# A change to a kernel

A Trainium2 kernel in raw Bass. Each change is traced through the code before it is run; then its result is given, and at the end why.

## The inputs

From the reference program:

~~~python
D_MODEL = 2048
BATCH = 1
SEQ = 256
DEPTH = 1
N_META = 16
BLOCK = 128
PAD = BLOCK - N_META
EPS = 1e-6
NEG = -1e30
FOX_HEADS = 8
FOX_HEAD_DIM = D_MODEL // 16
FOX_WIDTH = FOX_HEADS * FOX_HEAD_DIM
CONV_CH = D_MODEL // 2
CONV_K = 3
GLA_HEADS = 4
GLA_DK = D_MODEL // 16
GLA_DV = D_MODEL // 8
GLA_RANK = 16
GLA_TAU = 16.0
D_FF = D_MODEL * 11 // 4
MLP_CONV_K = 3
SPLIT_SIZES = (FOX_WIDTH, FOX_WIDTH, FOX_WIDTH, FOX_HEADS,
               CONV_CH, CONV_CH, CONV_CH,
               GLA_HEADS * GLA_DK, GLA_HEADS * GLA_DK, GLA_HEADS * GLA_DV, GLA_HEADS * GLA_DV, GLA_RANK,
               D_MODEL, D_MODEL, D_MODEL)
N_IN = sum(SPLIT_SIZES)
SPLIT_POINTS = tuple(sum(SPLIT_SIZES[:i + 1]) for i in range(len(SPLIT_SIZES) - 1))
FOX_F_START = 3 * FOX_WIDTH
kernel_name = 'hybrid_fox_shortconv_gla_block'
_drawn_inputs = setup_inputs
def setup_inputs(seed: int = 0) -> dict:
    key = jax.random.key(seed)
    ks = jax.random.split(key, 20)
    def nrm(k, shape, scale):
        return jax.random.normal(k, shape, jnp.float32) * scale
    w_in = nrm(ks[3], (DEPTH, D_MODEL, N_IN), D_MODEL ** -0.5)
    w_in = w_in.at[:, :, FOX_F_START:FOX_F_START + FOX_HEADS].multiply(0.1)
    return {
        'x': nrm(ks[0], (BATCH, SEQ, D_MODEL), 1.0),
        'meta_tokens': nrm(ks[1], (N_META, D_MODEL), 1.0),
        'norm1_g': 1.0 + nrm(ks[2], (DEPTH, D_MODEL), 0.1),
        'w_in': w_in,
        'fox_b_f': 3.0 + nrm(ks[4], (DEPTH, FOX_HEADS), 0.1),
        'gate_b': nrm(ks[5], (DEPTH, 3 * D_MODEL), 0.01),
        'conv_w': nrm(ks[6], (DEPTH, CONV_K, CONV_CH), CONV_K ** -0.5),
        'gla_w_g2': nrm(ks[7], (DEPTH, GLA_RANK, GLA_HEADS * GLA_DK), GLA_RANK ** -0.5),
        'gla_b_g': nrm(ks[8], (DEPTH, GLA_HEADS * GLA_DK), 0.1),
        'gla_norm_g': 1.0 + nrm(ks[9], (DEPTH, GLA_HEADS * GLA_DV), 0.1),
        'w_a_o': nrm(ks[10], (DEPTH, FOX_WIDTH, D_MODEL), FOX_WIDTH ** -0.5),
        'w_b_o': nrm(ks[11], (DEPTH, CONV_CH, D_MODEL), CONV_CH ** -0.5),
        'w_c_o': nrm(ks[12], (DEPTH, GLA_HEADS * GLA_DV, D_MODEL), (GLA_HEADS * GLA_DV) ** -0.5),
        'w_o': nrm(ks[13], (DEPTH, D_MODEL, D_MODEL), D_MODEL ** -0.5),
        'norm2_g': 1.0 + nrm(ks[14], (DEPTH, D_MODEL), 0.1),
        'w_up': nrm(ks[15], (DEPTH, D_MODEL, 2 * D_FF), D_MODEL ** -0.5),
        'mlp_conv_w': nrm(ks[16], (DEPTH, MLP_CONV_K, 2 * D_FF), MLP_CONV_K ** -0.5),
        'w_down': nrm(ks[17], (DEPTH, D_FF, D_MODEL), D_FF ** -0.5),
        'final_norm_g': 1.0 + nrm(ks[18], (D_MODEL,), 0.1),
    }
def setup_inputs(seed=0):
    import zlib
    import numpy as np
    out = dict(_drawn_inputs(seed))
    spreads = {}
    factors = {'fox_b_f': 50.656, 'gate_b': 24.155, 'gla_b_g': 4.522}
    for name, (base, spread) in spreads.items():
        noise = np.random.default_rng([zlib.crc32(name.encode()), seed]).standard_normal(out[name].shape)
        drawn = base * np.exp(spread * noise) if base else spread * noise
        out[name] = __import__('jax').numpy.asarray(drawn.astype(out[name].dtype))
    for name, factor in factors.items():
        out[name] = (out[name] * factor).astype(out[name].dtype)
    return out
~~~

## The kernel

This version passes the check below. Parts that the changes do not touch are left out, as marked.

~~~python
from contextlib import ExitStack
import concourse.bass as bass
from concourse import mybir
ALU = mybir.AluOpType
ACT = mybir.ActivationFunctionType
F32 = mybir.dt.float32
F32R = mybir.dt.float32r
AX_X = mybir.AxisListType.X
P = 128
EPS = 1e-6
NEG = -1e30
SLOTS = 4
LOOK = 3
KJ = 4
COLS = 256
DCOLS = 512
DAT, DPAD = 4, 128
class Phase:
    def __init__(self, prev, trips, segments, double=()):
        self.trips, self.n = trips, sum(segments)
        self.parts = [2 if m in double else 1 for m in range(len(segments))]
        self.base = prev.base + prev.trips * prev.n if prev else SLOTS
        self.land0 = [prev.land0[s] + prev.trips * prev.uses[s] for s in range(SLOTS)] if prev else [0] * SLOTS
        last = min(segments[-1], prev.segments[-1]) if prev else SLOTS
        self.segments = segments
        self.place = [(m, s) for m, length in enumerate(segments) for s in range(length)]
        self.back = [last if m == 0 else segments[m - 1] for m, _ in self.place]
        self.uses = [sum(n for n, length in zip(self.parts, segments) if length > s) for s in range(SLOTS)]
    def wrap(self, i, q):
        return (i, q) if q < self.n else (i + 1, q - self.n)
    def slot(self, q):
        return self.place[q % self.n][1]
    def panel(self, i, q):
        return i * self.n + (self.base + q)
    def before(self, i, q):
        return self.panel(i, q) - self.back[q % self.n] + 1
    def landed(self, i, q):
        i, q = self.wrap(i, q)
        m, s = self.place[q]
        loads = sum(n for n, length in zip(self.parts[:m + 1], self.segments) if length > s)
        return (i * self.uses[s]) * 16 + 16 * (self.land0[s] + loads)
def hybrid_layer(nc, x, meta_tokens, norm1_g, w_in, fox_b_f, gate_b, conv_w, gla_w_g2, gla_b_g,
                 gla_norm_g, w_a_o, w_b_o, w_c_o, w_o, norm2_g, w_up, mlp_conv_w, w_down,
                 final_norm_g, out):
    _, SEQ, D = x.shape
    META = meta_tokens.shape[0]
    T = META + SEQ
    KT = D // P
    FH = fox_b_f.shape[1]
    CONV_K, CH = conv_w.shape[1:]
    FW = w_a_o.shape[1]
    RANK, GK = gla_w_g2.shape[1:]
    GH = GK // P
    GV = w_c_o.shape[1]
    DFF = w_down.shape[1]
    FT = DFF // P
    BKT = FW // P
    Q0 = META - (CONV_K - 1)
    NQ = T - Q0
    QM = META - Q0
    C0 = Q0 - (CONV_K - 1)
    NC = T - C0
    QW = Q0 - C0
    SB = 4
    LEVELS = (64, 32, 16, 8, 4)
    LV = len(LEVELS)
    LEVEL_AT = (2 * P, 0, 3 * P, 4 * P, 5 * P)
    META_AT = 6 * P
    NA, NB = 4 * P, 2 * P + 2 * META
    NSB = T // SB
    DV = GV // GH
    assert META == 4 * SB and SEQ == 2 * P and FW == CH == GV == 8 * P and DV == 2 * P and CONV_K == 3
    FOX_Q = 0
    FOX_K = FOX_Q + FW
    FOX_V = FOX_K + FW
    FOX_F = FOX_V + FW
    SC_B = FOX_F + FH
    SC_C = SC_B + CH
    SC_H = SC_C + CH
    GLA_Q = SC_H + CH
    GLA_K = GLA_Q + GK
    GLA_V = GLA_K + GK
    GLA_R = GLA_V + GV
    GLA_LR = GLA_R + GV
    GATES = GLA_LR + RANK
    NWC, XC = 32, 256
    BR = Phase(None, GH, [4] * 9, double=(3,))
    GT = Phase(BR, D // COLS, [4, 4, 4, 3, 3])
    WO = Phase(GT, D // COLS // 2, [4, 4])
    UP = Phase(WO, DFF // COLS, [4, 4])
    DN = Phase(UP, D // DCOLS // 2, [4] * 11)
    BLK = 32
    VTOK_DMAS = (P // BLK) * (1 + P // BLK)
    GV_DMAS = VTOK_DMAS
    PT_DMAS = (P // BLK) * (2 + P // BLK)
    DK = KJ * COLS // DCOLS
    DQ = FT // DK
    BR_SET, BR_PER = (0, 0), (4, 4)
    SCQ, MXQ = 12, 24
    FS = T // 2
    NCV = CONV_K * CH // P
    GT_SET = tuple(BR_SET[s] + BR.trips * BR_PER[s] for s in range(2))
    WO_SET = tuple(GT_SET[s] + GT.trips * 3 for s in range(2))
    UP_SET = tuple(WO_SET[s] + WO.trips for s in range(2))
    DN_SET = tuple(UP_SET[s] + UP.trips for s in range(2))
    with ExitStack() as ctx:
        def sem(name):
            return ctx.enter_context(nc.semaphore(name))
        keep = ExitStack()
        def sb(name, shape, dt=F32, scope=None):
            return (scope or keep).enter_context(nc.sbuf_tensor(name, shape, dt))
        ps = ctx.enter_context(nc.psum_tensor("ps", [P, 8, 512], F32))
        AUX = [ps[:, 4 + b, :] for b in range(4)]
        ZB = [ps[:, 0, :], AUX[1], ps[:, 1, :], AUX[3]]
        def pset(s, n):
            return ps[:, 4:7:2, 0:n] if s == 2 else ps[:, 2 * s:2 * s + 2, 0:n]
        raw = sb("raw", [P, SLOTS, KJ * COLS])
        hi_all = sb("hi", [P, DPAD + SLOTS * KJ * COLS], F32R)
        hi = hi_all[:, DPAD:].rearrange("p (s n) -> p s n", s=SLOTS)
        lo_all = sb("lo", [P, DPAD + SLOTS * KJ * COLS], F32R)
        lo = lo_all[:, DPAD:].rearrange("p (s n) -> p s n", s=SLOTS)
        hT = sb("hT", [P, KT, T])
        par = sb("par", [P, 2 * KT + 3 * KT + 8 + GH])
        cvw = sb("cvw", [P, CONV_K, CH // P])
        mcw = sb("mcw", [P, CONV_K, 2 * FT])
        N2, GB, GN, BG = KT, 2 * KT, 5 * KT, 5 * KT + 8
        NPAR = BG + GH
        ident = sb("ident", [P, P])
        ones = sb("ones", [P, P])
        var = sb("var", [P, T])
        newt = sb("newt", [P, T])
        rinv = newt
        rstd = sb("rstd", [P, T])
        rs1 = sb("rs1", [P, T])
        sqsum = rs1
        g1 = sb("g1", [P, KT])
        warm = sb("warm", [P, 1])
        tokst = sb("tokst", [P, 4, 2])
        bf = sb("bf", [FH, 1])
        xn_scope = ExitStack()
        xh = sb("xh", [P, KT, T], F32R, xn_scope)
        xl = sb("xl", [P, KT, T], F32R, xn_scope)
        pro = ExitStack()
        xa = sb("xa", [P, XC], F32, pro)
# ... lines 145 to 166 left out
        crow_dram = nc.dram_tensor("crow_dram", [FH, T], F32, kind="Internal").ap()
# ... lines 168 to 209 left out
        NTRI = NSB * (SB * (SB + 1) // 2)
# ... lines 211 to 241 left out
        NG = D // DCOLS
        HC = DCOLS // 2
        H2T_DMAS = 2 * (P // BLK) ** 2
        ybuf = hT[:].rearrange("p k t -> p (k t)")[:, 0:NG * 2 * DCOLS].rearrange("p (g b n) -> p g b n", g=NG, b=2)
        gf = sb("gf", [P, NG, DCOLS])
        sq3 = sb("sq3", [P, 2, DCOLS])
        ysq = sb("ysq", [P, 2, NG + 1])
        ysum = sb("ysum", [P, 2, 2])
        landed = [sem(f"landed{s}") for s in range(SLOTS)]
        hi_ready = sem("hi_ready")
        lo_ready = sem("lo_ready")
        panel_used = sem("panel_used")
# ... lines 254 to 277 left out
        tri_sub, off_sub, tri_exp, off_exp = sem("tri_sub"), sem("off_sub"), sem("tri_exp"), sem("off_exp")
        off_abs, off_masked = sem("off_abs"), sem("off_masked")
        kd_ready, off_ready, tri_ready, qe_ready = sem("kd_ready"), sem("off_ready"), sem("tri_ready"), sem("qe_ready")
        gvb_ready, gvt_in = sem("gvb_ready"), sem("gvt_in")
        off_ps, tri_ps, st0_ps, st1_ps = sem("off_ps"), sem("tri_ps"), sem("st0_ps"), sem("st1_ps")
        st0_ready, st1_ready, att_ready, go_ps, go_copied = (sem(n) for n in ("st0_ready", "st1_ready", "att_ready", "go_ps", "go_copied"))
        gsq_sum = sem("gsq_sum")
        gstat_ps, gstat_inv, gstat_root = sem("gstat_ps"), sem("gstat_inv"), sem("gstat_root")
        crow_out, crep_in, cmask_step, cmask_ready, fvb_ready, vtok_in, score_ps = sem("crow_out"), sem("crep_in"), sem("cmask_step"), sem("cmask_ready"), sem("fvb_ready"), sem("vtok_in"), sem("score_ps")
        smax_ready, p_exp, p_ready, ptb_ready, pt_in, pv_ps = (sem(n) for n in ("smax_ready", "p_exp", "p_ready", "ptb_ready", "pt_in", "pv_ps"))
        r_silu, oc_full, oc_hi, oa_hi, oa_lo, ob_full, ob_hi, bo_lo = (sem(n) for n in ("r_silu", "oc_full", "oc_hi", "oa_hi", "oa_lo", "ob_full", "ob_hi", "bo_lo"))
        mix_full, mix_hi, mix_lo = sem("mix_full"), sem("mix_hi"), sem("mix_lo")
        h2_hi, h2_lo, h2_squared, h2sq_sum = (sem(n) for n in ("h2_hi", "h2_lo", "h2_squared", "h2sq_sum"))
        r2_ps, r2_step, r2_inv, r2_root = sem("r2_ps"), sem("r2_step"), sem("r2_inv"), sem("r2_root")
        gate_conv, gate_silu, act_full, act_hi, act_lo = (sem(n) for n in ("gate_conv", "gate_silu", "act_full", "act_hi_ok", "act_lo_ok"))
        gf_in, h2b_ready, h2t_in, y_squared, y_gained = (sem(n) for n in ("gf_in", "h2b_ready", "h2t_in", "y_squared", "y_gained"))
        fst_inv, fst_root, fst_ready, y_scaled, y_scaled_act, y_out = (
            sem(n) for n in ("fst_inv", "fst_root", "fst_ready", "y_scaled", "y_scaled_act", "y_out"))
        last_ps, last_sum, last_squared, most_ps, most_sum = (sem(n) for n in ("last_ps", "last_sum", "last_squared", "most_ps", "most_sum"))
        def panel(buf, s):
            return buf[:, s, :].rearrange("p (j n) -> p j n", j=KJ)
        def wide(buf, s):
            return buf[:, s, :].rearrange("p (j n) -> p j n", n=DCOLS)
        def part(ph, i, q, buf):
            at = DPAD + ph.slot(q) * KJ * COLS - (DAT if ph is DN and i * DN.n + q >= SLOTS else 0)
            return buf[:, at:at + KJ * COLS]
        def streamed(i, q, buf):
            return part(DN, i, q, buf).rearrange("p (j n) -> p j n", n=DCOLS)
        def store(eng, g, b):
            eng.dma_start(out[0, b * P:(b + 1) * P, g * DCOLS:(g + 1) * DCOLS], ybuf[:, g, b, :]).then_inc(y_out, 16)
        def tiles(buf, s, j, n):
            return buf[:, s, j * COLS + n * P:j * COLS + (n + 1) * P]
        tri_at = [NSB * sum(SB - u for u in range(r)) for r in range(SB)]
        def tri_r(r):
            return tri[:, tri_at[r]:tri_at[r] + NSB * (SB - r)].rearrange("p (i t) -> p i t", i=NSB)
        def subs(row):
            return row.rearrange("p (i t) -> p i t", t=SB)
        def halves(row, level):
            both = row.rearrange("p (i t) -> p i t", t=2 * level)
            return both[:, :, 0:level], both[:, :, level:2 * level]
        def chunks(row):
            return row[:, META:T].rearrange("p (c t) -> p c t", c=2)
        def attention_parts(h):
            return ((sc[:, h, 0:T], P, 0), (sc[:, h, T:T + META + P], P, 1), (sch[0:QM, h, 0:META], QM, 2))
        wi = w_in[0]
        block = ctx.enter_context(nc.Block())
        @block.sync
        def _(sp):
            def load_input(c):
                cols = slice(c * KJ * P, (c + 1) * KJ * P)
                sp.dma_start(xb[:, :, cols], x[0, :, cols].rearrange("(b p) n -> p b n", p=P)).then_inc(x_in[c], 16)
            load_input(0)
            sp.dma_start(prow[0:KT, 4, :], norm1_g[0].rearrange("(a b) -> a b", b=P)).then_inc(g1_in, 16)
            sp.dma_start(xa[:], meta_tokens.rearrange("m (c n) -> c m n", n=XC)).then_inc(xa_in, 16)
            def load(ph, i, q, w, k0, col):
                sp.wait_ge(lo_ready, ph.before(i, q))
                if k0 == 0:
                    sp.sem_inc(sp_turn, 1)
                s = ph.slot(q)
                sp.dma_start(panel(raw, s), w[k0 * P:(k0 + KJ) * P, bass.ds(col, COLS)].rearrange("(j p) n -> p j n", p=P)
                             ).then_inc(landed[s], 16)
            def branch_panels(i, p_, col):
                for q in range(4):
                    if i + p_ == 0 and q:
                        load_input(q)
                    load(BR, i, 4 * p_ + q, wi, q * KJ, i * COLS + col)
            for i in range(BR.trips):
                for p_, col in enumerate((SC_C, SC_H, SC_B)):
                    branch_panels(i, p_, col)
                    if i + p_ == 0:
                        for at, src, rows in ((N2, norm2_g[0], KT),
                                              (GB, gate_b[0], 3 * KT), (GN, gla_norm_g[0], 8), (BG, gla_b_g[0], GH)):
                            sp.dma_start(prow[at:at + rows, 0, :], src.rearrange("(a b) -> a b", b=P)).then_inc(par_in, 16)
                        sp.dma_start(prow[0:CONV_K * CH // P, 1, :],
                                     conv_w[0].rearrange("k (a b) -> (k a) b", b=P)).then_inc(par_in, 16)
# ... lines 353 to 356 left out
                for q in range(4):
                    sp.wait_ge(lo_ready, BR.before(i, 12 + q))
                    s = BR.slot(12 + q)
                    for n, col in enumerate((GLA_Q, GLA_K)):
                        sp.dma_start(panel(raw, s)[:, :, n * P:(n + 1) * P],
                                     wi[q * KJ * P:(q + 1) * KJ * P, bass.ds(i * P + col, P)]
                                     .rearrange("(j p) n -> p j n", p=P)).then_inc(landed[s], 16)
                for p_, col in enumerate((GLA_V, FOX_V, FOX_K, FOX_Q, GLA_R)):
# ... lines 365 to 378 left out
            for i in range(DN.trips):
                for q in range(DN.n):
                    sp.wait_ge(lo_ready, DN.before(i, q))
                    k0, g = (q % DQ) * DK, 2 * i + q // DQ
                    if q % DQ == 0:
# ... lines 384 to 395 left out
        def _(pool):
# ... lines 397 to 405 left out
            def blocks(row, c, width):
                return row.rearrange("p (c i t) -> p c i t", c=c, t=width)
# ... lines 408 to 447 left out
            for i in range(BR.trips):
# ... lines 449 to 466 left out
                for fb in range(P // BLK):
                    own = slice(fb * BLK, (fb + 1) * BLK)
                    nc.gpsimd.dma_start(vtok0[0:META, :, own], fvm[fb * BLK:fb * BLK + META, :, :]).then_inc(vtok_in, 16)
                    for tb in range(P // BLK):
# ... lines 471 to 476 left out
                for h in range(2):
                    for rows, at, keys, own in parts:
                        ins = nc.gpsimd.tensor_scalar(cmask[0:rows, h, at:at + keys], crep[0:rows, h, 0:keys], -1.0,
                                                      own[0:rows, 2 * i + h:2 * i + h + 1], ALU.mult, ALU.add)
                ins.then_inc(cmask_step, 1)
                pool.wait_ge(cmask_step, i + 1)
                for h in range(2):
                    for rows, at, keys, base in ((P, META + P, P, 0), (P, T + META, P, 0), (QM, T + META + P, META, Q0)):
                        part = cmask[0:rows, h, at:at + keys]
                        ins = nc.gpsimd.affine_select(out=part, in_=part, compare_op=ALU.is_ge, fill=NEG, base=base,
                                                      pattern=[[-1, keys]], channel_multiplier=1)
                ins.then_inc(cmask_ready, 1)
                pool.wait_ge(ptb_ready, i + 1)
                six = [t.rearrange("p h (n x) -> p (h n) x", x=P) for t in (pt[:], ptb)]
                for qb in range(P // BLK):
                    rows, at = slice(qb * BLK, (qb + 1) * BLK), QM + qb * BLK
                    for c in range(2):
                        nc.gpsimd.dma_start(pt0[0:META, :, at + c * P:at + c * P + BLK],
                                            ptm[qb * BLK:qb * BLK + META, :, c, :]).then_inc(pt_in, 16)
                    for kb in range(P // BLK):
                        keys = slice(kb * BLK, (kb + 1) * BLK)
                        nc.gpsimd.dma_start(six[0][keys, :, rows], six[1][rows, :, keys]).then_inc(pt_in, 16)
            for g in range(NG):
                pool.wait_ge(h2b_ready, 4 * g + 4)
                for b in range(2):
                    for fb in range(P // BLK):
                        for tb in range(P // BLK):
                            at = b * P + tb * BLK
                            rows = ybuf[tb * BLK:(tb + 1) * BLK, g, b, :].rearrange("p (n f) -> p n f", f=P)
                            nc.gpsimd.dma_start(rows[:, :, fb * BLK:(fb + 1) * BLK],
                                                h2b[fb * BLK:(fb + 1) * BLK, :, at:at + BLK]).then_inc(h2t_in, 16)
            pool.wait_ge(gf_in, 16)
            for g in range(NG - 1):
                pool.wait_ge(y_squared, 2 * g + 2)
                nc.gpsimd.tensor_tensor(ybuf[:, g], ybuf[:, g], gf[:, g].unsqueeze(1).broadcast_to([P, 2, DCOLS]),
                                        ALU.mult).then_inc(y_gained, 1)
        @block.scalar
        def _(act):
            def round_panel(ph, i, q):
                s = ph.slot(q)
                act.wait_ge(landed[s], ph.landed(i, q))
                act.wait_ge(panel_used, ph.before(i, q))
                nc.scalar.copy(part(ph, i, q, hi_all), raw[:, s, :]).then_inc(hi_ready, 1)
            def pair_done(ph, i, q):
                act.wait_ge(panel_used, ph.panel(i, q) + 1)
            act.sem_inc(hi_ready, SLOTS)
            act.wait_ge(const_set, 3)
            nc.scalar.activation(warm[:], ones[:, 0:1], ACT.Sqrt)
            def square_input(b):
                act.wait_ge(x_squared, b + 1)
                nc.scalar.activation(xsq[:], xb[:, b, :], ACT.Square, accum_out=ssq[:, b:b + 1]).then_inc(x_squared, 1)
            def copy_input(c):
                act.wait_ge(xt_ps, 2 * c + 1)
                nc.scalar.copy(hT[:, 4 * c:4 * c + 2, META:T], AUX[2 * c % 4].rearrange("p (k t) -> p k t", k=2)
                               ).then_inc(xt_copied, 1)
            def round_input(pair):
                act.wait_ge(xt_odd_copied if pair % 2 else xt_copied, pair // 2 + 1)
                for kt in (2 * pair, 2 * pair + 1):
                    ins = nc.scalar.activation(xh[:, kt, :], hT[:, kt, :], ACT.Copy, scale=g1[:, kt:kt + 1])
                ins.then_inc(xg_hi, 1)
            copy_input(0)
            act.wait_ge(g1_ps, 1)
            nc.scalar.copy(g1[:], ps[:, 2, 0:KT]).then_inc(g1_ok, 1)
            act.wait_ge(g1_ok, 1)
            act.wait_ge(xa_copied, 1)
            for c in range(4):
                if c:
# ... lines 544 to 552 left out
            def first_branch(q):
# ... lines 554 to 558 left out
                if q == 5:
                    act.wait_ge(par_t, 1)
                    nc.scalar.copy(par[:, N2:], AUX[0][:, N2:NPAR])
                    nc.scalar.copy(cvw[:].rearrange("p k a -> p (k a)"), AUX[0][:, NPAR:NPAR + NCV])
                    nc.scalar.copy(mcw[:].rearrange("p k a -> p (k a)"), AUX[0][:, NPAR + NCV:NPAR + NCV + CONV_K * 2 * FT]
                                   ).then_inc(par_ok, 1)
                    act.wait_ge(par_ok, 1)
# ... lines 566 to 583 left out
            def mixers(i, q):
# ... lines 585 to 601 left out
                if q == 15:
                    act.wait_ge(st0_ps, i + 1)
                    nc.scalar.copy(state[:, 0, :], AUX[3][:, 0:DV]).then_inc(st0_ready, 1)
                if q == 17:
                    act.wait_ge(go_ps, i + 1)
# ... lines 607 to 614 left out
                if i == 0 and q == 5:
                    act.wait_ge(ctok_ps, 1)
                    nc.scalar.copy(ctok[:].rearrange("p b h -> p (b h)"), AUX[3][:, 0:2 * FH])
                    nc.scalar.copy(ctok0[:], AUX[3][0:QM, 2 * FH:3 * FH]).then_inc(ctok_copied, 1)
                if q in (22, 23):
                    h = q - 22
# ... lines 621 to 628 left out
                if q == 28:
                    act.wait_ge(oc_full, i + 1)
                    nc.scalar.copy(bo_h[:, 2, bass.ds(i * 2, 2), Q0:T], sil[:]).then_inc(oc_hi, 1)
                if q == 35:
                    act.wait_ge(pv_ps, i + 1)
# ... lines 634 to 636 left out
            for i in range(BR.trips):
                for q in range(BR.n):
# ... lines 639 to 646 left out
                    if q == SCQ - 1:
                        act.wait_ge(ob_full, i + 1)
                        nc.scalar.copy(bo_h[:, 1, bass.ds(i * 2, 2), Q0:T], cy).then_inc(ob_hi, 1)
            def gate_trip(i, first):
                for q in range(GT.n):
# ... lines 652 to 663 left out
                    if q == GT.n - 1:
                        act.wait_ge(mix_full, i + 1)
                        nc.scalar.copy(mix_h[:, bass.ds(i * 2, 2), Q0:T], mixf[:]).then_inc(mix_hi, 1)
            gate_trip(0, True)
            with act.Fori(1, GT.trips) as i:
# ... lines 669 to 681 left out
            def up_trip(i, first):
                for q in range(UP.n):
                    round_panel(UP, i, q + LOOK)
                    if first and q == 1:
                        act.wait_ge(r2_inv, 1)
                        nc.scalar.activation(rstd[:, 0:NQ], rinv[:, 0:NQ], ACT.Sqrt).then_inc(r2_root, 1)
                    if q == 5:
                        act.wait_ge(gate_conv, i + 1)
                        nc.scalar.activation(yg[:], yg[:], ACT.Silu).then_inc(gate_silu, 1)
                    if q == UP.n - 1:
                        act.wait_ge(act_full, i + 1)
                        nc.scalar.copy(act_h[:, bass.ds(i * 2, 2), :], yu[:]).then_inc(act_hi, 1)
            up_trip(0, True)
            with act.Fori(1, UP.trips) as i:
                up_trip(i, False)
            def down_trip(i):
                for q in range(DN.n):
                    if not (i == DN.trips - 1 and q + LOOK >= DN.n):
                        round_panel(DN, i, q + LOOK)
                    g = 2 * i + q // DQ
                    if i == DN.trips - 1 and q == 2:
                        nc.scalar.activation(warm[:], ones[:, 0:1], ACT.Sqrt)
                    if q % DQ == DQ - 1 and g < NG - 1:
                        for b in range(2):
                            act.wait_ge(set_free[g % 2], DN_SET[g % 2] + 2 * (g // 2) + b + 1)
                            nc.scalar.activation(sq3[:, b, :], ybuf[:, g, b, :], ACT.Square,
                                                 accum_out=ysq[:, b, g:g + 1]).then_inc(y_squared, 1)
            for i in range(DN.trips):
                down_trip(i)
            def square_last(b, part):
                act.wait_ge(last_sum, b + part + 1)
                cols = slice(0, DCOLS) if b == 0 else slice(part * HC, (part + 1) * HC)
                nc.scalar.activation(sq3[:, b, cols], ybuf[:, NG - 1, b, cols], ACT.Square,
                                     accum_out=ysq[:, b, NG - 1 + part:NG + part]).then_inc(last_squared, 1)
            def root_last(b):
                act.wait_ge(fst_inv, b + 1)
                nc.scalar.activation(tokst[:, 2, b:b + 1], tokst[:, 1, b:b + 1], ACT.Sqrt, scale=-1.0).then_inc(fst_root, 1)
            def scale_rows(g, b):
                nc.scalar.activation(ybuf[:, g, b, :], ybuf[:, g, b, :], ACT.Copy, scale=tokst[:, 2, b:b + 1]).then_inc(y_scaled_act, 1)
# ... lines 721 to 731 left out
            for n, g in enumerate((1, 2)):
                scale_rows(g, 1)
                act.wait_ge(y_scaled_act, n + 2)
                store(act, g, 1)
        @block.vector
        def _(dve):
            chain = [0, 0, 0]
            def link(ins):
                chain[2] += 1
                ins.then_inc(vec, 1)
            def linked(i):
                dve.wait_ge(vec, i * chain[1] + (chain[0] + chain[2]))
            def trip(per):
                chain[1], chain[2] = per, 0
            def trips_done(trips):
                assert chain[1] == chain[2], chain
                chain[0] += trips * chain[1]
                chain[1] = chain[2] = 0
            def straight_done():
                chain[0] += chain[2]
                chain[2] = 0
            def split_panel(ph, i, q):
                s = ph.slot(q)
                dve.wait_ge(hi_ready, ph.panel(i, q) + 1)
                nc.vector.tensor_tensor(part(ph, i, q, lo_all), raw[:, s, :], part(ph, i, q, hi_all).bitcast(F32),
                                        ALU.subtract).then_inc(lo_ready, 1)
            def pair_done(ph, i, q):
                dve.wait_ge(panel_used, ph.panel(i, q) + 1)
            def root_step(i, n):
                link(nc.vector.tensor_tensor(newt[:, 0:n], rstd[:, 0:n], rstd[:, 0:n], ALU.mult))
                linked(i)
                link(nc.vector.scalar_tensor_tensor(out=newt[:, 0:n], in0=newt[:, 0:n], scalar=-0.5, in1=var[:, 0:n],
                                                    op0=ALU.mult, op1=ALU.mult))
                linked(i)
                link(nc.vector.scalar_tensor_tensor(out=rstd[:, 0:n], in0=newt[:, 0:n], scalar=1.5, in1=rstd[:, 0:n],
                                                    op0=ALU.add, op1=ALU.mult))
                linked(i)
            def evacuate(dst, ph, i, q, st, n, a=0):
                pair_done(ph, i, q)
                r = rs1[:, a:a + n].unsqueeze(1).broadcast_to([P, 2, n])
                acc = pset(st, NC)[:, :, QW:] if n == NQ else pset(st, n)
                nc.vector.tensor_tensor(dst, acc, r, ALU.mult).then_inc(set_free[st], 1)
            dve.sem_inc(lo_ready, SLOTS)
            trip(0)
            nc.vector.memset(var[:, 0:P], 0.0).then_inc(warm_set, 1)
            dve.wait_ge(const_set, 2)
            nc.vector.tensor_reduce(fsel[:], ident[:].rearrange("p (j r) -> p r j", r=NWC)[:, 0:FH, :], AX_X, ALU.add).then_inc(sel_ready, 1)
            nc.vector.tensor_reduce(msel[:], ident[:].rearrange("p (c m) -> p m c", m=META), AX_X, ALU.add).then_inc(sel_ready, 1)
            nc.vector.memset(sst[:], 1.0)
# ... lines 781 to 786 left out
            for n in range(2):
                ins = nc.vector.tensor_copy(hT[:, n:KT:2, 0:META],
                                            ps[:, 1, n * P:(n + 1) * P].rearrange("p (c m) -> p c m", m=META))
            ins.then_inc(xa_copied, 1)
            def split_input(pair):
                dve.wait_ge(xg_hi, pair + 1)
                for kt in (2 * pair, 2 * pair + 1):
                    ins = nc.vector.scalar_tensor_tensor(out=xl[:, kt, :], in0=hT[:, kt, :], scalar=g1[:, kt:kt + 1],
                                                         in1=xh[:, kt, :].bitcast(F32), op0=ALU.mult, op1=ALU.subtract)
                ins.then_inc(xg_lo, 1)
            for c in range(4):
# ... lines 798 to 803 left out
                if c == 1:
                    dve.wait_ge(msum_ps, 1)
                    link(nc.vector.tensor_copy(sst[0:META, 3, 2:3], ps[0:META, 3, 0:1]))
            def first_branch(q):
                if q == 2:
# ... lines 809 to 857 left out
            def mixers(i, q):
# ... lines 859 to 946 left out
                if q in (21, 22):
                    h = q - 21
                    S = AUX[1 + 2 * h]
# ... lines 950 to 1101 left out
            with dve.Fori(0, WO.trips) as i:
                for q in range(WO.n):
                    split_panel(WO, i, q + LOOK)
                    if q % 4 == 3:
                        pair = q // 4
                        at = bass.ds(i * 4 + 2 * pair, 2)
                        pair_done(WO, i, q)
                        nc.vector.tensor_tensor(hT[:, at, Q0:T], hT[:, at, Q0:T], pset(pair, NC)[:, :, QW:], ALU.add).then_inc(set_free[pair], 1)
                        dve.wait_ge(h2_squared, i * 2 + (pair + 1))
                        for n in range(2):
# ... lines 1112 to 1120 left out
            def up_trip(i, first, group=None):
                trip(5)
                for q in range(UP.n):
# ... lines 1124 to 1146 left out
                    if q % 4 == 3:
# ... lines 1148 to 1150 left out
                        nc.vector.tensor_tensor(uu[:], pset(half, NC)[:, :, QW:], rstd[:, 0:NQ].unsqueeze(1).broadcast_to([P, 2, NQ]),
                                                ALU.mult).then_inc(set_free[half], 1)
                        dve.wait_ge(set_free[half], i + (UP_SET[half] + 1))
                        for k in range(CONV_K):
                            for n in range(2):
# ... lines 1156 to 1191 left out
            for i in range(DN.trips):
                down_trip(i)
            def add_last(b, part):
                dve.wait_ge(last_ps, b + part + 1)
                cols = slice(0, DCOLS) if b == 0 else slice(part * HC, (part + 1) * HC)
                own = ybuf[:, NG - 1, b, cols]
                acc = ps[:, 2 * ((NG - 1) % 2) + b, :] if b == 0 else AUX[part][:, 0:HC]
                nc.vector.tensor_tensor(own, own, acc, ALU.add).then_inc(last_sum, 1)
            def add_most():
                dve.wait_ge(most_ps, 1)
                own = ybuf[:, NG - 1, 1, :]
                nc.vector.tensor_tensor(own, own, ps[:, 2 * ((NG - 1) % 2) + 1, :], ALU.add).then_inc(most_sum, 1)
                dve.wait_ge(most_sum, 1)
            def mean_last(b, part, into):
                dve.wait_ge(last_squared, b + part + 1)
                link(nc.vector.scalar_tensor_tensor(out=into, in0=ysq[:, b, NG - 1 + part:NG + part], scalar=-4.0 / D,
                                                    in1=ysum[:, 1, b:b + 1], op0=ALU.mult, op1=ALU.add))
                linked(0)
            def invert_last(b):
                mean_last(b, b, tokst[:, 0, b:b + 1])
                nc.vector.reciprocal(tokst[:, 1, b:b + 1], tokst[:, 0, b:b + 1]).then_inc(fst_inv, 1)
            def refine_last(b):
                root = tokst[:, 2, b:b + 1]
                dve.wait_ge(fst_root, b + 1)
                link(nc.vector.scalar_tensor_tensor(out=tokst[:, 3, b:b + 1], in0=root, scalar=tokst[:, 0, b:b + 1],
                                                    in1=root, op0=ALU.mult, op1=ALU.mult))
                linked(0)
                nc.vector.scalar_tensor_tensor(out=root, in0=tokst[:, 3, b:b + 1], scalar=3.0, in1=root,
                                               op0=ALU.add, op1=ALU.mult).then_inc(fst_ready, 1)
                dve.wait_ge(fst_ready, b + 1)
            def scale_rows(g, b):
                if g < NG - 1:
                    nc.vector.tensor_scalar(ybuf[:, g, b, :], ybuf[:, g, b, :], tokst[:, 2, b:b + 1], None, ALU.mult).then_inc(y_scaled, 1)
                else:
                    nc.vector.scalar_tensor_tensor(out=ybuf[:, g, b, :], in0=ybuf[:, g, b, :], scalar=tokst[:, 2, b:b + 1],
                                                   in1=gf[:, g, :], op0=ALU.mult, op1=ALU.mult).then_inc(y_scaled, 1)
# ... lines 1228 to 1249 left out
        def _(pe):
            def use_panel(ph, i, q, st, moving, n, first, last, skip=0, between=None):
                pe.wait_ge(lo_ready, ph.panel(i, q) + 1)
                s = ph.slot(q)
                for m in range(2):
# ... lines 1255 to 1265 left out
            def x_window(kt0, a, n):
                return lambda j: (xh[:, kt0 + j, a:a + n], xl[:, kt0 + j, a:a + n])
            pe.sem_inc(panel_used, SLOTS)
            def keep_warm(n, w):
                for _ in range(n):
                    nc.tensor.matmul(ps[:, 3, 0:P], w, w, start=True, stop=True)
            def input_pair(pair):
                pe.wait_ge(x_in[pair // 2], 16)
                if pair >= 4:
                    pe.wait_ge(xt_odd_copied if pair % 2 else xt_copied, pair // 2 - 1)
                for n in range(2):
                    cols = slice((2 * pair + n) * P, (2 * pair + n + 1) * P)
                    for b in range(2):
                        ins = nc.tensor.transpose(AUX[pair % 4][:, n * SEQ + b * P:n * SEQ + (b + 1) * P], xb[:, b, cols], ident[:])
                ins.then_inc(xt_ps, 1)
            def input_chunk(c):
                input_pair(2 * c)
                input_pair(2 * c + 1)
# ... lines 1284 to 1287 left out
            pe.wait_ge(g1_in, 16)
            nc.tensor.transpose(ps[:, 2, 0:KT], prow[0:KT, 4, :], ident[0:KT, 0:KT]).then_inc(g1_ps, 1)
            pe.wait_ge(xa_in, 16)
            for n in range(2):
# ... lines 1292 to 1297 left out
            def first_branch(q):
                if q == 0:
                    pe.wait_ge(x_squared, 1)
                    pe.wait_ge(sel_ready, 2)
                    nc.tensor.matmul(ps[0:META, 3, 0:1], msel[:], ssq[:, 2:3], start=True, stop=True).then_inc(msum_ps, 1)
                if q == 4:
                    pe.wait_ge(par_in, 128)
# ... lines 1305 to 1372 left out
            def fox_scores(i):
                pe.wait_ge(set_free[0], i * BR_PER[0] + (BR_SET[0] + 4))
                pe.wait_ge(set_free[1], i * BR_PER[1] + (BR_SET[1] + 3))
                pe.wait_ge(go_copied, i + 1)
                for h in range(2):
                    S = AUX[1 + 2 * h]
                    nc.tensor.matmul(S[:, 0:T], fq[:, h, META + P:T], fk[:, h, 0:T], start=True, stop=True)
                    nc.tensor.matmul(S[:, T:T + META + P], fq[:, h, META:META + P], fk[:, h, 0:META + P], start=True, stop=True)
                    nc.tensor.matmul(S[0:QM, T + META + P:432], fq[:, h, Q0:META], fk[:, h, 0:META], start=True,
                                     stop=True).then_inc(score_ps, 1)
            def fox_rows():
                pe.wait_ge(c_ready, 1)
                pe.wait_ge(z_abs, 1)
                pe.wait_ge(z_min, 1)
                for c in range(2):
                    nc.tensor.transpose(AUX[3][:, c * FH:(c + 1) * FH], crow[:, META + c * P:META + (c + 1) * P], ident[0:FH, 0:FH])
                nc.tensor.transpose(AUX[3][0:QM, 2 * FH:3 * FH], crow[:, Q0:META], ident[0:FH, 0:FH]).then_inc(ctok_ps, 1)
            def fox_output(i):
                pe.wait_ge(pt_in, (i + 1) * PT_DMAS * 16)
                pe.wait_ge(vtok_in, (i + 1) * VTOK_DMAS * 16)
                for h in range(2):
                    o = AUX[1 + 2 * h]
                    nc.tensor.matmul(o[:, Q0:T], vtok0[:, h, :], pt0[:, h, :], start=True, stop=False)
                    nc.tensor.matmul(o[:, META:T], vtok[:, 2 * h, :], pt[:, h, 0:2 * P], start=False, stop=False)
                    ins = nc.tensor.matmul(o[:, META + P:T], vtok[:, 2 * h + 1, :], pt[:, h, 2 * P:3 * P], start=False, stop=True)
                ins.then_inc(pv_ps, 1)
            def mixers(i, q):
                gla_state_parts(i, q)
                if q == 16:
                    gla_output(i)
                if q == 20:
                    pe.wait_ge(gsq_sum, i + 1)
                    nc.tensor.matmul(AUX[0][:, 0:NQ], ones[:], osq[:, 0, :], start=True, stop=True).then_inc(gstat_ps, 1)
                    fox_scores(i)
                if q == 34:
                    fox_output(i)
                if i == 0 and q == 4:
                    fox_rows()
            window = [(C0, NC)] * 3 + [(0, T)] * 4 + [(C0, NC)] * 2
            for i in range(BR.trips):
                for q in range(BR.n):
# ... lines 1414 to 1416 left out
                    if q % 4 == 0 and pair != 2 and i + before > 0:
                        pe.wait_ge(set_free[st], i * BR_PER[st] + (BR_SET[st] + before))
                    if i == 0 and pair == 0:
                        pe.wait_ge(xg_lo, 2 * (q + 1))
# ... lines 1421 to 1428 left out
                    between = (lambda c: lambda: input_chunk(c))(q + 2) if i == 0 and q < 2 else None
                    use_panel(BR, i, q, st, x_window((q % 4) * KJ, a, n), n, q % 4 == 0, q % 4 == 3, C0 if pair == 3 else 0, between)
                    if i == 0 and q < SCQ:
                        first_branch(q)
# ... lines 1433 to 1436 left out
            def gate_trip(i, first):
                for q in range(GT.n):
                    if q < 12:
                        g, kq = q // 4, q % 4
                        st, before = g % 2, g // 2
                        mv = x_window(kq * KJ, C0, NC)
                        last = 3
                    else:
                        g, kq = (q - 12) // 2, q % 2
                        st, before = (g + 1) % 2, 1 + (g + 1) // 2
                        mv = (lambda g, k0: lambda j: (bo_h[:, g, k0 + j, C0:T], bo_l[:, g, k0 + j, C0:T]))(g, kq * KJ)
                        last = 1
                    if kq == 0:
                        pe.wait_ge(set_free[st], i * 3 + (GT_SET[st] + before))
                    if first and q == 12:
                        pe.wait_ge(oa_lo, BR.trips)
                        pe.wait_ge(pads_zero, 6)
                    use_panel(GT, i, q, st, mv, NC, kq == 0, kq == last)
                    if first and q < SCQ:
                        mixers(BR.trips - 1, q + MXQ)
# ... lines 1457 to 1459 left out
            with pe.Fori(0, WO.trips) as i:
                for q in range(WO.n):
                    st, kq = q // 4, q % 4
                    if kq == 0:
                        pe.wait_ge(set_free[st], i + WO_SET[st])
                    pe.wait_ge(mix_lo, 2 * kq + 2)
                    use_panel(WO, i, q, st, (lambda k0: lambda j: (mix_h[:, k0 + j, C0:T], mix_l[:, k0 + j, C0:T]))(kq * KJ),
                              NC, kq == 0, kq == 3)
            def up_trip(i, first):
                for q in range(UP.n):
                    st, kq = q // 4, q % 4
                    if kq == 0:
                        pe.wait_ge(set_free[st], i + UP_SET[st])
                    if first:
                        pe.wait_ge(h2_lo, 2 * kq + 2)
                    use_panel(UP, i, q, st, x_window(kq * KJ, C0, NC), NC, kq == 0, kq == 3)
                    if first and q == 1:
                        pe.wait_ge(h2sq_sum, KT)
                        nc.tensor.matmul(AUX[0][:, 0:NQ], ones[:], sqsum[:, 0:NQ], start=True, stop=True).then_inc(r2_ps, 1)
            up_trip(0, True)
            with pe.Fori(1, UP.trips) as i:
                up_trip(i, False)
            def down_rows(i, q, b, last=False):
                st = (i * 2 + q // DQ) % 2
                for j in range(DK):
                    kt = (q % DQ) * DK + j
                    w_hi, w_lo = streamed(i, q, hi_all)[:, j, :], streamed(i, q, lo_all)[:, j, :]
                    acc, tok = ps[:, 2 * st + b, :], slice(b * P, (b + 1) * P)
                    end = kt == FT - 1 or (last and q == DN.n - 2 and j == DK - 1)
                    nc.tensor.matmul(acc, act_h[:, kt, tok], w_hi, start=kt == 0, stop=False)
                    nc.tensor.matmul(acc, act_l[:, kt, tok], w_hi, start=False, stop=False)
                    ins = nc.tensor.matmul(acc, act_h[:, kt, tok], w_lo, start=False, stop=end)
                return ins
            def last_columns(half):
                cols, tok = slice(half * HC, (half + 1) * HC), slice(P, 2 * P)
                acc = AUX[half][:, 0:HC]
                for j in range(DK):
                    kt = FT - DK + j
                    w_hi, w_lo = (streamed(DN.trips - 1, DN.n - 1, buf)[:, j, cols] for buf in (hi_all, lo_all))
                    nc.tensor.matmul(acc, act_h[:, kt, tok], w_hi, start=j == 0, stop=False)
                    nc.tensor.matmul(acc, act_l[:, kt, tok], w_hi, start=False, stop=False)
                    ins = nc.tensor.matmul(acc, act_h[:, kt, tok], w_lo, start=False, stop=j == DK - 1)
                ins.then_inc(last_ps, 1)
            def down_trip(i):
                for q in range(DN.n - SLOTS if i == DN.trips - 1 else DN.n):
                    g, kq = 2 * i + q // DQ, q % DQ
                    st = g % 2
                    if kq == 0:
                        pe.wait_ge(set_free[st], DN_SET[st] + 2 * (g // 2))
                    if g == 0:
                        pe.wait_ge(act_lo, kq + 1)
                    pe.wait_ge(lo_ready, DN.panel(i, q) + 1)
                    for b in range(2):
                        ins = down_rows(i, q, b)
                    ins.then_inc(panel_used, 1)
            for i in range(DN.trips):
                down_trip(i)
            for q in range(DN.n - SLOTS, DN.n):
                pe.wait_ge(lo_ready, DN.panel(DN.trips - 1, q) + 1)
                ins = down_rows(DN.trips - 1, q, 0)
            ins.then_inc(last_ps, 1)
            for q in range(DN.n - SLOTS, DN.n - 1):
                ins = down_rows(DN.trips - 1, q, 1, True)
            ins.then_inc(most_ps, 1)
            last_columns(0)
            last_columns(1)
_INS = ['x', 'meta_tokens', 'norm1_g', 'w_in', 'fox_b_f', 'gate_b', 'conv_w', 'gla_w_g2', 'gla_b_g', 'gla_norm_g',
        'w_a_o', 'w_b_o', 'w_c_o', 'w_o', 'norm2_g', 'w_up', 'mlp_conv_w', 'w_down', 'final_norm_g']
def kernel(**inputs):
# ... lines 1529 to 1534 left out
    for name in _INS:
        a = _np.ascontiguousarray(inputs[name])
        arrays[f"in_{name}_dram"] = a
        args.append(nc.dram_tensor(f"in_{name}_dram", a.shape, _mybir.dt.from_np(a.dtype), kind="ExternalInput").ap())
    args.append(nc.dram_tensor("out_dram", inputs['x'].shape, F32, kind="ExternalOutput").ap())
    hybrid_layer(nc, *args)
    r = _run(nc, [arrays], core_ids=[0])
    return r.results[0]["out_dram"]
~~~

## The check

Each version is built for the chip and then run in the instruction-level simulator with its race detector on. The run must end, and the outputs must be finite and agree with the reference within bounds. A version can fail by a data race, a semaphore race, a deadlock, NaN or inf, wrong values, a read of memory that it has not written, or a refusal by the build. The simulator fills memory that was never written with NaN and refuses most reads of bytes that still belong to an earlier tile.

## Change 1, to the kernel above

~~~diff
--- before.py
+++ after.py
@@ -14,7 +14,9 @@
 KJ = 4
 COLS = 256
 DCOLS = 512
-DAT, DPAD = 4, 128
+DAT, DPAD = 4, 64
+WROW = COLS + 4
+WSLOT = KJ * WROW
 class Phase:
     def __init__(self, prev, trips, segments, double=()):
         self.trips, self.n = trips, sum(segments)
@@ -115,9 +117,9 @@
         def pset(s, n):
             return ps[:, 4:7:2, 0:n] if s == 2 else ps[:, 2 * s:2 * s + 2, 0:n]
         raw = sb("raw", [P, SLOTS, KJ * COLS])
-        hi_all = sb("hi", [P, DPAD + SLOTS * KJ * COLS], F32R)
+        hi_all = sb("hi", [P, DPAD + SLOTS * WSLOT], F32R)
         hi = hi_all[:, DPAD:].rearrange("p (s n) -> p s n", s=SLOTS)
-        lo_all = sb("lo", [P, DPAD + SLOTS * KJ * COLS], F32R)
+        lo_all = sb("lo", [P, DPAD + SLOTS * WSLOT], F32R)
         lo = lo_all[:, DPAD:].rearrange("p (s n) -> p s n", s=SLOTS)
         hT = sb("hT", [P, KT, T])
         par = sb("par", [P, 2 * KT + 3 * KT + 8 + GH])
@@ -299,14 +301,20 @@
         def wide(buf, s):
             return buf[:, s, :].rearrange("p (j n) -> p j n", n=DCOLS)
         def part(ph, i, q, buf):
-            at = DPAD + ph.slot(q) * KJ * COLS - (DAT if ph is DN and i * DN.n + q >= SLOTS else 0)
-            return buf[:, at:at + KJ * COLS]
+            s = ph.slot(q)
+            if ph is DN:
+                at = DPAD + s * WSLOT - (DAT if i * DN.n + q >= SLOTS else 0)
+                return buf[:, at:at + KJ * COLS].rearrange("p (j n) -> p j n", n=COLS)
+            return buf[:, DPAD + s * WSLOT:DPAD + (s + 1) * WSLOT].rearrange("p (j n) -> p j n", j=KJ)[:, :, 0:COLS]
         def streamed(i, q, buf):
-            return part(DN, i, q, buf).rearrange("p (j n) -> p j n", n=DCOLS)
+            if i == 0 and q < LOOK:
+                return part(UP, 0, q, buf).rearrange("p (j h) n -> p j h n", h=2)
+            at = DPAD + DN.slot(q) * WSLOT - (DAT if i * DN.n + q >= SLOTS else 0)
+            return buf[:, at:at + KJ * COLS].rearrange("p (j h n) -> p j h n", h=2, n=COLS)
         def store(eng, g, b):
             eng.dma_start(out[0, b * P:(b + 1) * P, g * DCOLS:(g + 1) * DCOLS], ybuf[:, g, b, :]).then_inc(y_out, 16)
         def tiles(buf, s, j, n):
-            return buf[:, s, j * COLS + n * P:j * COLS + (n + 1) * P]
+            return buf[:, s, j * WROW + n * P:j * WROW + (n + 1) * P]
         tri_at = [NSB * sum(SB - u for u in range(r)) for r in range(SB)]
         def tri_r(r):
             return tri[:, tri_at[r]:tri_at[r] + NSB * (SB - r)].rearrange("p (i t) -> p i t", i=NSB)
@@ -516,7 +524,7 @@
                 s = ph.slot(q)
                 act.wait_ge(landed[s], ph.landed(i, q))
                 act.wait_ge(panel_used, ph.before(i, q))
-                nc.scalar.copy(part(ph, i, q, hi_all), raw[:, s, :]).then_inc(hi_ready, 1)
+                nc.scalar.copy(part(ph, i, q, hi_all), panel(raw, s)).then_inc(hi_ready, 1)
             def pair_done(ph, i, q):
                 act.wait_ge(panel_used, ph.panel(i, q) + 1)
             act.sem_inc(hi_ready, SLOTS)
@@ -753,7 +761,7 @@
             def split_panel(ph, i, q):
                 s = ph.slot(q)
                 dve.wait_ge(hi_ready, ph.panel(i, q) + 1)
-                nc.vector.tensor_tensor(part(ph, i, q, lo_all), raw[:, s, :], part(ph, i, q, hi_all).bitcast(F32),
+                nc.vector.tensor_tensor(part(ph, i, q, lo_all), panel(raw, s), part(ph, i, q, hi_all).bitcast(F32),
                                         ALU.subtract).then_inc(lo_ready, 1)
             def pair_done(ph, i, q):
                 dve.wait_ge(panel_used, ph.panel(i, q) + 1)
@@ -1483,19 +1491,19 @@
                 st = (i * 2 + q // DQ) % 2
                 for j in range(DK):
                     kt = (q % DQ) * DK + j
-                    w_hi, w_lo = streamed(i, q, hi_all)[:, j, :], streamed(i, q, lo_all)[:, j, :]
-                    acc, tok = ps[:, 2 * st + b, :], slice(b * P, (b + 1) * P)
+                    w_hi, w_lo = streamed(i, q, hi_all)[:, j], streamed(i, q, lo_all)[:, j]
+                    acc, tok = ps[:, 2 * st + b, :].rearrange("p (h n) -> p h n", h=2), slice(b * P, (b + 1) * P)
                     end = kt == FT - 1 or (last and q == DN.n - 2 and j == DK - 1)
                     nc.tensor.matmul(acc, act_h[:, kt, tok], w_hi, start=kt == 0, stop=False)
                     nc.tensor.matmul(acc, act_l[:, kt, tok], w_hi, start=False, stop=False)
                     ins = nc.tensor.matmul(acc, act_h[:, kt, tok], w_lo, start=False, stop=end)
                 return ins
             def last_columns(half):
-                cols, tok = slice(half * HC, (half + 1) * HC), slice(P, 2 * P)
+                tok = slice(P, 2 * P)
                 acc = AUX[half][:, 0:HC]
                 for j in range(DK):
                     kt = FT - DK + j
-                    w_hi, w_lo = (streamed(DN.trips - 1, DN.n - 1, buf)[:, j, cols] for buf in (hi_all, lo_all))
+                    w_hi, w_lo = (streamed(DN.trips - 1, DN.n - 1, buf)[:, j, half] for buf in (hi_all, lo_all))
                     nc.tensor.matmul(acc, act_h[:, kt, tok], w_hi, start=j == 0, stop=False)
                     nc.tensor.matmul(acc, act_l[:, kt, tok], w_hi, start=False, stop=False)
                     ins = nc.tensor.matmul(acc, act_h[:, kt, tok], w_lo, start=False, stop=j == DK - 1)
~~~

### Trace

1. Inventory, in diff order.
- Constants: `DPAD` goes from 128 to 64; `WROW = 260` and `WSLOT = 1040` are new.
- `hi_all` and `lo_all` become `DPAD + SLOTS * WSLOT` wide; the views `hi` and `lo` follow.
- `part` returns a 3-D view: stride-260 rows outside DN, packed rows in DN.
- `streamed` becomes 4-D, with a separate case for DN panels 0 to 2.
- `tiles` steps by `WROW`.
- `round_panel` and `split_panel` read `panel(raw, s)`.
- `down_rows` uses `[:, j]` and a 3-D `acc`; `last_columns` indexes `half`.
- No semaphore, wait or PSUM bank changes.

2. Size. Before: 128 + 4*1024 = 4224 elements. After: 64 + 4*1040 = 4224 elements. Both tensors keep their bytes, so space does not change. `hi_all[:, DPAD:]` has 4160 elements and splits into s=4, n=1040. For slot 3, the non-DN `part` covers 64+3120 = 3184 to 4224, exactly the end.

3. Does the non-DN view agree between writer and reader? `part` for slot s gives rows at 64 + 1040s + 260j, 256 wide. `tiles(buf, s, j, n)` on `hi` gives offset 260j + 128n inside slot s, which starts at 64 + 1040s. For n=1, j=3 it covers 908 to 1036 in the slot; row 3 of `part` covers 780 to 1036. The four gap columns 256 to 259 of a row are neither written nor read. The matmul lines of `use_panel` (1255 to 1265) are left out. `tiles` is the printed helper for such reads, and an argument of `raw` there would be wrong, but no printed line shows one.

4. Shapes of the rounding pair. `panel(raw, s)` splits 1024 elements into [P,4,256]. `part` is [P,4,256] outside DN by `j=KJ` and the slice 0:256, and in DN by `n=COLS`. The ACT copy and the DVE subtraction thus have equal shapes, and `.bitcast(F32)` keeps the 4-byte size. Partitions come only from dim 0 and the added dims step within the row, as the Trainium skill page on SBUF requires. The start offset 64*4 bytes, the shift of 4 elements and the 1040-byte row stride are all multiples of 4, which meets its element alignment rule. The DVE instruction's inputs all start at partition 0, so the quadrant hang does not arise.

5. Who writes DN panels 0, 1 and 2? ACT's `up_trip` calls `round_panel(UP, i, q + LOOK)` for q = 0..7, in the last trip i=21 for indices 8, 9, 10. `UP.slot(8..10)` = 0, 1, 2, so `part(UP, ...)` writes stride-260 rows. ACT's `down_trip` starts at `round_panel(DN, 0, 3)`. The boundary is therefore q < LOOK = 3, matching `if i == 0 and q < LOOK` in `streamed`, which reads `part(UP, 0, q, buf)` with slots 0, 1, 2. The DVE lines of `up_trip` and `down_trip` that split these panels are left out; if they follow ACT's look-ahead, as WO's printed `split_panel(WO, i, q + LOOK)` does, lo has the same layout.

6. Are the values in the right order there? DN raw panels hold two k-rows of 512, since DK = 4*256/512 = 2. Flat index 512j + n equals 256*(2j+h) + n'. Rounded into row 2j+h of the padded view, the split `(j h)` with h=2 returns j, h, n'. `[:, j]` gives [P,2,256], row stride 260, and `acc` viewed as `(h n)` puts h*256+n' at the same PSUM columns as before. This totals 512 fp32, one bank, within the matmul's limit.

7. DN panel 3 and later. Panel 3: both functions use 64+3120 = 3184, unshifted as 3 < SLOTS. Panel 4: slot 0 at 60 to 1084 in both. Middle crossing: at i=0, q=43 ACT rounds index 46, slot 46 % 44 = 2, shifted since 46 >= 4; PE reads i=1, q=2, where 44+2 >= 4 shifts too: 2140 in both. Last panel i=1, q=43: slot 3, 3180 to 4204 in both. `last_columns` takes `[:, j, half]`, 256 columns from half*256, equal to the former `cols`, and writes `AUX[half][:, 0:HC]`, also 256.

8. Does a shifted panel touch a neighbour still in use? A write to slot s waits only for the earlier occupant of slot s. Slot 1 shifted starts at 64+1040-4 = 1100. The padded panel 0 in slot 0 has row 3 at 844 to 1100, so it ends just at that start. Slot 0 shifted covers 60 to 1084. Slot 2 shifted starts at 2140; padded slot 1 ends at 1104+780+256 = 2140. Slot 3 shifted starts at 3180; padded slot 2 ends at 2144+1036 = 3180. Panel 3 unshifted covers 3184 to 4208, clear of slot 2. The four-column shift falls exactly in the gap, so no new cross-slot access exists. The bytes 60 to 63 lie in the pad, which no printed line uses.

9. Same-slot reuse. DN panel 4 overwrites padded panel 0. ACT waits on `panel_used` for `DN.before(0, 4)`, with back 4, which is panel 0's count plus one. PE increments `panel_used` on the last matmul of the panel, and the Trainium skill's TensorE page gives in-order completion of matmuls. Panel 3 waits with `last = min(4, 4)`, again the UP occupant of slot 3. DVE's lo write waits on `hi_ready`, which follows that ACT wait. All of this closes in the wider layout because each occupant stays in its own region.

10. Other users of the changed names. `wide(hi, s)` would fail to split 1040 by 512, but its printed consumer in DN was already `streamed`; `raw` keeps 1024 per slot, so loads through `panel(raw, s)` and `wide(raw, s)` are intact. The 16 double-loaded panels of BR fill raw columns 0:128 and 128:256 of each j, matching `tiles` n = 0 and 1. A hidden use of `hi_all[:, 0:DPAD]` as 128 columns cannot be judged.

11. PE legality. The moving operand has strides [260 or 256, 2] and [1, 256], inner contiguous. The PSUM output stays contiguous over 512 columns, so the cacheline warning does not bite. Start flags and accumulation groups keep their banks. The Trainium skill does not state a further limit on two-dim moving operands.

12. Weighing. No fault was found. The riskiest new access is PE's read of DN panels 0 to 2, written through UP's padded view; it closes by `if i == 0 and q < LOOK: return part(UP, 0, q, buf)...` against ACT's `round_panel(UP, i, q + LOOK)`. The remaining doubt is the hidden lines of `use_panel` and DVE's look-ahead. The forecast is a pass.

Verdict before the run: it passes the check (chance of passing: 88 in 100).

### Result

The version passed the check. It also gave the right result on a Trainium2 chip.

## Why change 1 passed

A near version read memory that it had not written, or went out of bounds:

~~~text
RuntimeError: Attempt to read data for sbuf tensor hi (id: 7) accessed memory that's partially uninitialized
~~~

From that version to this one:

~~~diff
--- before.py
+++ after.py
@@ -308,6 +308,8 @@
             return buf[:, DPAD + s * WSLOT:DPAD + (s + 1) * WSLOT].rearrange("p (j n) -> p j n", j=KJ)[:, :, 0:COLS]
         def streamed(i, q, buf):
+            if i == 0 and q < LOOK:
+                return part(UP, 0, q, buf).rearrange("p (j h) n -> p j h n", h=2)
             at = DPAD + DN.slot(q) * WSLOT - (DAT if i * DN.n + q >= SLOTS else 0)
-            return buf[:, at:at + KJ * COLS].rearrange("p (j n) -> p j n", n=DCOLS)
+            return buf[:, at:at + KJ * COLS].rearrange("p (j h n) -> p j h n", h=2, n=COLS)
         def store(eng, g, b):
             eng.dma_start(out[0, b * P:(b + 1) * P, g * DCOLS:(g + 1) * DCOLS], ybuf[:, g, b, :]).then_inc(y_out, 16)
@@ -1490,6 +1492,6 @@
                 for j in range(DK):
                     kt = (q % DQ) * DK + j
-                    w_hi, w_lo = streamed(i, q, hi_all)[:, j, :], streamed(i, q, lo_all)[:, j, :]
-                    acc, tok = ps[:, 2 * st + b, :], slice(b * P, (b + 1) * P)
+                    w_hi, w_lo = streamed(i, q, hi_all)[:, j], streamed(i, q, lo_all)[:, j]
+                    acc, tok = ps[:, 2 * st + b, :].rearrange("p (h n) -> p h n", h=2), slice(b * P, (b + 1) * P)
                     end = kt == FT - 1 or (last and q == DN.n - 2 and j == DK - 1)
                     nc.tensor.matmul(acc, act_h[:, kt, tok], w_hi, start=kt == 0, stop=False)
@@ -1498,9 +1500,9 @@
                 return ins
             def last_columns(half):
-                cols, tok = slice(half * HC, (half + 1) * HC), slice(P, 2 * P)
+                tok = slice(P, 2 * P)
                 acc = AUX[half][:, 0:HC]
                 for j in range(DK):
                     kt = FT - DK + j
-                    w_hi, w_lo = (streamed(DN.trips - 1, DN.n - 1, buf)[:, j, cols] for buf in (hi_all, lo_all))
+                    w_hi, w_lo = (streamed(DN.trips - 1, DN.n - 1, buf)[:, j, half] for buf in (hi_all, lo_all))
                     nc.tensor.matmul(acc, act_h[:, kt, tok], w_hi, start=j == 0, stop=False)
                     nc.tensor.matmul(acc, act_l[:, kt, tok], w_hi, start=False, stop=False)
~~~

The risk lies where the weight layout changes between phases. In UP's last trip `round_panel(UP, i, q + LOOK)` rounds indices 8, 9 and 10, which are DN panels 0 to 2, through UP's rows of 256 written columns at stride 260. The pass holds because `streamed` reads them back with `if i == 0 and q < LOOK: return part(UP, 0, q, buf)...`. From panel 3 on, writer and reader both use packed rows at the same start.

The near version has no such branch. Its `buf[:, at:at + KJ * COLS].rearrange("p (j n) -> p j n", n=DCOLS)` reads a flat run. For panel 0 that is columns 64 to 1088 of `hi`, and the first `[:, j, :]`, 64 to 576, crosses 320 to 323, the gap after row 0. No printed writer has filled those columns by then, since every phase before DN uses the 260 stride. The message, "partially uninitialized" on `hi`, fits that read. Panel 0 is likely the first met, as the message names no instruction.

With the 4-D view, `[:, j]` gives 2 by 256 operands, and the `acc` split by `(h n)` covers the same 512 PSUM columns. The rule that a read must cover only written memory comes from the check and its message.

The trace in hindsight. The forecast was right. Steps 5 and 6 decided it, naming the three hand-over panels and the view that reads them.
Step 2 is false in "covers 64+3120 = 3184 to 4224, exactly the end": after `[:, :, 0:COLS]` the last column written ends at 3184 + 780 + 256 = 4220.
Step 8 is false in "The bytes 60 to 63 lie in the pad, which no printed line uses": columns 60 to 63 are written and read by slot 0 shifted, at 64 - 4 = 60, as that step's own "60 to 1084" says.
Steps 3 and 5 rested on left-out lines of `use_panel` and of DVE's `up_trip` and `down_trip`; step 10 left hidden uses of the pad open. The pass settles these doubts for this version.

To carry over. When a buffer's rows gain gaps, look at the panels that one phase's look-ahead writes and the next phase reads: the reader must use the writer's layout for exactly those panels, or it reads gap columns that nobody wrote.
